# A change to a kernel

A Trainium2 kernel in Tile. Each change is traced through the code before it is run; then its result is given, and at the end why.

## The inputs

From the reference program:

~~~python
D_MODEL = 1024
BATCH = 1
SEQ = 256
DEPTH = 2
N_EVEN = (DEPTH + 1) // 2
N_ODD = DEPTH // 2
S5_WIDTH = D_MODEL // 2
S5_GROUP = 16
S5_GROUPS = S5_WIDTH // S5_GROUP
S5_STATE = 64
S5_MIN_STEP = 0.001
S5_MAX_STEP = 0.1
SB_HEAD_DIM = 64
SB_HEADS = (D_MODEL // 2) // SB_HEAD_DIM
SB_WIDTH = SB_HEADS * SB_HEAD_DIM
EVEN_IN = S5_WIDTH + 3 * SB_WIDTH
EVEN_MIX = S5_WIDTH + SB_WIDTH
FOX_HEAD_DIM = 64
FOX_HEADS = D_MODEL // FOX_HEAD_DIM
FOX_WIDTH = FOX_HEADS * FOX_HEAD_DIM
ODD_IN = 3 * FOX_WIDTH + FOX_HEADS
D_FF = 2816
N_EXPERTS = 8
TOP_K = 2
D_FF_EXPERT = 3584
Q_BLOCK = 128
RMS_EPS = 1e-6
kernel_name = "hybrid_s5_stickbreak_fox_moe"
F32 = jnp.float32
_drawn_inputs = setup_inputs
def setup_inputs(seed: int = 0) -> dict:
    key = jax.random.key(seed)
    ks = iter(jax.random.split(key, 40))
    def nrm(shape, scale):
        return jax.random.normal(next(ks), shape, F32) * scale
    def gain(shape):
        return 1.0 + 0.02 * jax.random.normal(next(ks), shape, F32)
    E, O = N_EVEN, N_ODD
    G, H, P = S5_GROUPS, S5_GROUP, S5_STATE
    n_idx = jnp.arange(P, dtype=F32)
    inp = {}
    inp["x"] = nrm((BATCH, SEQ, D_MODEL), 1.0)
    inp["ev_norm_mix"] = gain((E, D_MODEL))
    inp["ev_w_in"] = nrm((E, D_MODEL, EVEN_IN), D_MODEL ** -0.5)
    inp["s5_a_re"] = -0.5 + 0.01 * jax.random.normal(next(ks), (E, G, P), F32)
    inp["s5_a_im"] = math.pi * n_idx + 0.01 * jax.random.normal(next(ks), (E, G, P), F32)
    inp["s5_b_re"] = nrm((E, G, P, H), (2.0 * H) ** -0.5)
    inp["s5_b_im"] = nrm((E, G, P, H), (2.0 * H) ** -0.5)
    inp["s5_c_re"] = nrm((E, G, H, P), P ** -0.5)
    inp["s5_c_im"] = nrm((E, G, H, P), P ** -0.5)
    inp["s5_d"] = nrm((E, G, H), 1.0)
    inp["s5_log_step"] = jax.random.uniform(next(ks), (E, G), F32, math.log(S5_MIN_STEP), math.log(S5_MAX_STEP))
    inp["s5_w_glu"] = nrm((E, S5_WIDTH, S5_WIDTH), S5_WIDTH ** -0.5)
    inp["s5_b_glu"] = nrm((E, S5_WIDTH), 0.01)
    inp["ev_w_out"] = nrm((E, EVEN_MIX, D_MODEL), EVEN_MIX ** -0.5)
    inp["ev_norm_ffn"] = gain((E, D_MODEL))
    inp["ffn_w_gate"] = nrm((E, D_MODEL, D_FF), D_MODEL ** -0.5)
    inp["ffn_w_up"] = nrm((E, D_MODEL, D_FF), D_MODEL ** -0.5)
    inp["ffn_w_down"] = nrm((E, D_FF, D_MODEL), D_FF ** -0.5)
    inp["od_norm_mix"] = gain((O, D_MODEL))
    inp["od_w_in"] = nrm((O, D_MODEL, ODD_IN), D_MODEL ** -0.5)
    inp["fox_b_f"] = jax.random.uniform(next(ks), (O, FOX_HEADS), F32, 1.0, 6.0)
    inp["od_w_out"] = nrm((O, FOX_WIDTH, D_MODEL), FOX_WIDTH ** -0.5)
    inp["od_norm_ffn"] = gain((O, D_MODEL))
    inp["moe_w_router"] = nrm((O, D_MODEL, N_EXPERTS), D_MODEL ** -0.5)
    inp["moe_w_gate"] = nrm((O, N_EXPERTS, D_MODEL, D_FF_EXPERT), D_MODEL ** -0.5)
    inp["moe_w_up"] = nrm((O, N_EXPERTS, D_MODEL, D_FF_EXPERT), D_MODEL ** -0.5)
    inp["moe_w_down"] = nrm((O, N_EXPERTS, D_FF_EXPERT, D_MODEL), D_FF_EXPERT ** -0.5)
    inp["final_norm"] = gain((D_MODEL,))
    return inp
def setup_inputs(seed=0):
    import zlib
    import numpy as np
    out = dict(_drawn_inputs(seed))
    spreads = {}
    factors = {'s5_a_re': 64.0,
     's5_b_glu': 8.0,
     'ev_norm_ffn': 2.817,
     'od_norm_mix': 7.821,
     'final_norm': 9.704,
     'od_norm_ffn': 8.0}
    for name, (base, spread) in spreads.items():
        noise = np.random.default_rng([zlib.crc32(name.encode()), seed]).standard_normal(out[name].shape)
        drawn = base * np.exp(spread * noise) if base else spread * noise
        out[name] = __import__('jax').numpy.asarray(drawn.astype(out[name].dtype))
    for name, factor in factors.items():
        out[name] = (out[name] * factor).astype(out[name].dtype)
    return out
~~~

## The kernel

This version passes the check below. Parts that the changes do not touch are left out, as marked.

~~~python
import math
from contextlib import ExitStack
import concourse.bass as bass
import concourse.tile as tile
from concourse import mybir
from concourse._compat import with_exitstack
from concourse.bass import ds
from concourse.masks import make_identity
F32 = mybir.dt.float32
F32R = mybir.dt.float32r
I32 = mybir.dt.int32
AF = mybir.ActivationFunctionType
OP = mybir.AluOpType
AX = mybir.AxisListType
PSUM = bass.MemoryType.PSUM
P = 128
T = 256
D = 1024
KD = D // P
EPS = 1e-6
NEG = -1.0e30
SBH = 8
FXH = 16
FF = 2816
NE = 8
FFE = 3584
HALF = FFE // 2
# ... lines 28 to 33 stand in the diff
                      reason="order")
class Weights:
    def __init__(self, tc, rings, pools, ahead):
        self.nc, self.rings, self.pools, self.ahead = tc.nc, rings, pools, ahead
        self.order = lambda ins, first: issue_behind(tc, ins, first)
        self.halves, self.tiles, self.slots = [], {}, []
        self.loaded, self.done, self.taken, self.end, self.raw = 0, 0, 0, 0, 0
        self.out = {}
        self.pieces = 2
        self.behind = ()
    def add(self, load, f, n=2048, split=True):
        self.halves.append((load, f, n))
        if split:
            self.end = self.raw = len(self.halves)
    def more(self, pools):
        k = self.done % len(self.pools)
        self.pools = pools + self.pools[k:] + self.pools[:k]
        k = len(self.pools) - self.done % len(self.pools)
        self.pools = self.pools[k:] + self.pools[:k]
        self.ahead += len(pools)
    def grow(self, pool, tag, n):
        self.rings.append([pool, tag, n])
# ... lines 56 to 68 left out
    def split_one(self):
        i = self.done
        _, f, n = self.halves[i]
# ... lines 72 to 74 left out
        h, l = (pool.tile([P, 2048], F32R, name=f"{x}{i}", tag=x)[:, :n].rearrange("p (a b) -> p a b", b=f)
                for x in ("hi", "lo"))
        step = m // self.pieces
        for j in range(0, m, step):
            s = slice(j, j + step)
            ins = self.nc.scalar.copy(h[:, s], src[:, s]).ins
            ins2 = self.nc.vector.tensor_sub(l[:, s], src[:, s], h[:, s].bitcast(F32)).ins
            self.last = (ins, ins2)
# ... lines 83 to 86 left out
        self.give(i)
    def give(self, i):
        self.slots[i][2] += 1
        self.fill()
    def next(self):
        i = self.taken
        while self.done <= min(i + self.ahead, self.end - 1):
            self.split_one()
        self.taken += 1
        return self.out.pop(i)
    def take(self):
        i = self.raw
        self.raw += 1
        return i, self.tiles.pop(i)
# ... lines 101 to 103 left out
    def matmul(self, *a, **k):
        r = self.pe.matmul(*a, **k)
        self.tc.keep_in_program_order(r)
        return r
# ... lines 108 to 111 left out
class Tables:
# ... lines 113 to 117 left out
    def load(self, name):
        ins = self.act.preload_act_table_set(name).ins
        for first in self.seen or ([self.table] if self.table is not None else []):
# ... lines 121 to 132 left out
):
    nc = tc.nc
    dbg = dbg or {}
    act, vec, pool_e, pe = nc.scalar, nc.vector, nc.gpsimd, nc.tensor
# ... lines 137 to 139 left out
    const = ctx.enter_context(tc.tile_pool(name="const", bufs=1, side="left"))
    persist = ctx.enter_context(tc.tile_pool(name="persist", bufs=1, side="left"))
    ring = ctx.enter_context(tc.tile_pool(name="ring", bufs=4, side="left"))
    splits = [ctx.enter_context(tc.tile_pool(name=f"splits{i}", bufs=1, side="left")) for i in range(2)]
# ... lines 144 to 146 left out
    def bank(name):
        return ps.tile([P, 512], F32, name=name, tag="b")
    W = Weights(tc, [[ring, "w", 2]], list(splits), 1)
    def block(v, parts=1):
# ... lines 151 to 155 left out
        W.add(load, f, k * f)
# ... lines 157 to 166 left out
    def half_row(src, e, k, h):
        v = src[0, e, k * P:(k + 1) * P, h * HALF:(h + 1) * HALF]
        W.add(lambda t: in_turn(t[:, :HALF], v), HALF, split=False)
    def down_rows(e, h, b):
        v = moe_w_down[0, e, h * HALF:(h + 1) * HALF, :].rearrange("(p b) f -> p b f", b=NB)[:, b:b + 2]
        W.add(lambda t: in_turn(t.rearrange("p (b f) -> p b f", b=2), v), D, split=False)
# ... lines 173 to 191 left out
    for e in range(NE):
        for h in range(2):
            for src in (moe_w_gate, moe_w_up):
                for k in range(KD):
                    half_row(src, e, k, h)
        for h in range(2):
            for b in range(0, NB, 2):
# ... lines 199 to 205 left out
    xT = persist.tile([P, KD, T], F32, name="xT", tag="xT")
    r1 = tc.alloc_tile_pool(name="r1", bufs=1, side="right")
# ... lines 208 to 211 left out
    g0 = tc.alloc_tile_pool(name="g0", bufs=1, side="left")
    r2c = tc.alloc_tile_pool(name="r2c", bufs=1, side="right")
    r2 = tc.alloc_tile_pool(name="r2", bufs=1, side="right")
# ... lines 215 to 218 left out
    ghi = g0.tile([P, KD, T], F32R, name="ghi")
    glo = g0.tile([P, KD, T], F32R, name="glo")
# ... lines 221 to 253 left out
    def finish_tile(k, gain, src):
        vec.tensor_add(xT[:, k], xT[:, k], src)
        i1 = act.activation(ghi[:, k], xT[:, k], AF.Copy, scale=gain[:, k:k + 1]).ins
        i2 = vec.scalar_tensor_tensor(glo[:, k], xT[:, k], gain[:, k:k + 1], ghi[:, k].bitcast(F32), op0=OP.mult,
                                      op1=OP.subtract).ins
        return i1, i2
    def squares():
        for k in range(KD):
# ... lines 262 to 267 left out
    def rsqrt(src, m, r, act_fn):
        act_fn(r, src, AF.Ln, scale=1.0 / D, bias=epst)
        act_fn(r, r, AF.Exp, scale=-0.5)
        vec.tensor_scalar(m, src, 1.0 / D, EPS, op0=OP.mult, op1=OP.add)
        vec.tensor_mul(m, m, r)
        vec.tensor_mul(m, m, r)
        vec.scalar_tensor_tensor(m, m, -0.5, r, op0=OP.mult, op1=OP.mult)
        def last(o, s_):
            vec.scalar_tensor_tensor(o, r[:, s_], 1.5, m[:, s_], op0=OP.mult, op1=OP.add)
        return last
    def finish_norm(compact=False, sq=None):
        sq = sq or [ssq]
        b = bank("nrm")
        for i, s_ in enumerate(sq):
            pe.matmul(b[:, :T], ones, s_, start=i == 0, stop=i == len(sq) - 1, skip_group_check=True)
        if compact:
            for t in range(2):
                for i, s_ in enumerate(sq):
                    pe.matmul(b[:, T + t:T + t + 1], s_[:, t * P:(t + 1) * P], ones[:, 0:1], start=False,
                              stop=i == len(sq) - 1, skip_group_check=True)
        n = T + 2 if compact else T
        rt = work.tile([P, 2, T + 2], F32, name="rt", tag="rt")
        last = rsqrt(b[:, :n], rt[:, 1, :n], rt[:, 0, :n], fn)
        last(rstdB, slice(0, T))
        if compact:
            last(rstdC, slice(T, T + 2))
    def mm3(o, whi, wlo, rhi, rlo, start, stop):
        first = pe.matmul(o, whi, rhi, start=start, stop=False, skip_group_check=True).ins
        pe.matmul(o, wlo, rhi, start=False, stop=False, skip_group_check=True)
        return first, pe.matmul(o, whi, rlo, start=False, stop=stop, skip_group_check=True).ins
    def gemm_cols(outs, ks, hi, lo, rh, rl, first, last, behind=None):
        rh, rl = (r if isinstance(r, list) else [r[:, k] for k in range(r.shape[1])] for r in (rh, rl))
        for o, c0, fresh in outs:
            for i, k in enumerate(ks):
                ends = mm3(o, hi[:, i, c0:c0 + P], lo[:, i, c0:c0 + P], rh[k], rl[k],
                           start=first and fresh and i == 0, stop=last and i == len(ks) - 1)
                if behind is not None:
                    issue_behind(tc, ends[0], behind)
        return ends[1]
    def split2(hi, lo, src):
        return act.copy(hi, src).ins, vec.tensor_sub(lo, src, hi.bitcast(F32)).ins
    def run(g, n=None):
        while n is None or n > 0:
            try:
                next(g)
            except StopIteration:
                return False
            if n is not None:
                n -= 1
        return True
# ... lines 318 to 336 left out
    pool_e.affine_select(mask0, mask0, pattern=[[1, P]], compare_op=OP.is_gt, fill=NEG, base=0, channel_multiplier=-1)
# ... lines 338 to 348 left out
    def cmul(eng, o_re, o_im, a_re, a_im, b_re, b_im, t):
        eng.tensor_tensor(t[0], a_re, b_re, op=OP.mult)
        eng.tensor_tensor(t[1], a_im, b_im, op=OP.mult)
        eng.tensor_tensor(t[2], a_re, b_im, op=OP.mult)
        eng.tensor_tensor(t[3], a_im, b_re, op=OP.mult)
        eng.tensor_tensor(o_re, t[0], t[1], op=OP.subtract)
        return eng.tensor_tensor(o_im, t[2], t[3], op=OP.add).ins
# ... lines 356 to 360 left out
    def s5_small():
# ... lines 362 to 365 left out
        vec.tensor_scalar(ang[:, 1], ang[:, 0], math.pi / 2, None, op0=OP.add)
        fn(rho, ra, AF.Exp)
        fn(rho4, ra, AF.Exp, scale=4.0)
    def s5_powers():
        ARE, AIM = par[:, 16:32], par[:, 32:48]
        fn.load(SILU)
        issue_behind(tc, fn.table, W.last[0])
# ... lines 373 to 375 left out
        vec.tensor_scalar(red, ang, 1.0 / (2 * math.pi), magic, op0=OP.mult, op1=OP.add)
        vec.tensor_scalar(red, red, magic, None, op0=OP.subtract)
        vec.scalar_tensor_tensor(ang, red, -c1, ang, op0=OP.mult, op1=OP.add)
        vec.scalar_tensor_tensor(ang, red, -c2, ang, op0=OP.mult, op1=OP.add)
# ... lines 380 to 390 left out
        vec.tensor_scalar(nre, ar, -1.0, None, op0=OP.add)
# ... lines 392 to 401 left out
    def s5_tables():
# ... lines 403 to 406 left out
        yield
# ... lines 408 to 412 left out
        while m < 64:
            yield
# ... lines 415 to 424 left out
        yield
# ... lines 426 to 429 left out
    def expand(eng, o, a, m):
        eng.tensor_tensor(o, a[:, :, None, :].to_broadcast([P, 16, 2, 16]),
                          masks[:, m][:, None, :, None].to_broadcast([P, 16, 2, 16]), op=OP.mult)
    def s5_b():
# ... lines 434 to 436 left out
        yield
        for k in range(4):
# ... lines 439 to 442 left out
            yield
            if k < 3:
                cmul(pool_e, nxt[0], nxt[1], cur[0], cur[1], bc(ar, 16), bc(ai, 16), t4)
                cur, nxt = nxt, cur
                yield
    def s5_bt():
        for ri in range(2):
            for q in range(4):
# ... lines 451 to 454 left out
                yield
    def s5_c():
        cn = r2c.tile([P, 4, 16, 16], F32, name="ccn", tag="cn")
        cur, nxt = [cn[:, 0], cn[:, 1]], [cn[:, 2], cn[:, 3]]
        for ri in range(2):
# ... lines 460 to 464 left out
            for two in range(2):
                hs = slice(64 * two, 64 * two + 64)
                act.copy(cur[ri][hs], bv[hs, :, two, :])
            yield
        for tau in range(5):
# ... lines 470 to 473 left out
            yield
            if tau < 4:
                cmul(pool_e, nxt[0], nxt[1], cur[0], cur[1], bc(ar, 16), bc(ai, 16), t4)
                cur, nxt = nxt, cur
                yield
    def s5_k():
        b = bank("kk")
        for ut in range(4):
            for ri in range(2):
                for j in range(4):
                    pr = 4 * ut + j
                    pe.matmul(b[32 * j:32 * j + 32, ut * P:(ut + 1) * P],
                              B0[ri][:, pr, :], Call[ri][:, 0:4, pr, :],
                              start=ut == 0 and ri == 0, stop=ri == 1, skip_group_check=True)
# ... lines 488 to 491 left out
    xb = [bank("xt") for _ in range(KD // 2)]
    for k in range(KD):
# ... lines 494 to 496 left out
    for k in range(KD):
        o = xb[k // 2][:, (k % 2) * T:(k % 2 + 1) * T]
        act.activation(ghi[:, k], o, AF.Copy, scale=gain0[:, k:k + 1])
        vec.scalar_tensor_tensor(glo[:, k], o, gain0[:, k:k + 1], ghi[:, k].bitcast(F32), op0=OP.mult, op1=OP.subtract)
    W.rings[0][2] += 1
    W.fill()
    def first_norm():
        for k2 in range(KD // 2):
# ... lines 505 to 508 left out
        W.behind = (squared, summed)
        finish_norm(compact=True, sq=[sqs[:, 0, 0:T], sqs[:, 0, T:2 * T]])
        for k2 in range(KD // 2):
            (vec.tensor_copy if k2 % 2 else act.copy)(xT[:, 2 * k2:2 * k2 + 2], xb[k2].rearrange("p (a t) -> p a t", a=2))
    def proj(dst, scale=None, norm=None):
        bs = [bank("pj") for _ in range(2)]
        outs = [(bs[f // 2][:, (f % 2) * T:(f % 2 + 1) * T], f * P, f % 2 == 0) for f in range(4)]
        for h in range(2):
            hi, lo = W.next()
            for f in range(4):
                gemm_cols([outs[f]], [4 * h + i for i in range(4)], hi, lo, ghi, glo, h == 0, h == 1)
                if norm and h == 0 and f == 3:
                    norm()
                if h and f % 2:
                    j = f // 2
                    src = bs[j].rearrange("p (a t) -> p a t", a=2)
                    if scale is None:
                        vec.tensor_tensor(dst[:, 2 * j:2 * j + 2], src, rB2, op=OP.mult)
                    else:
                        vec.scalar_tensor_tensor(dst[:, 2 * j:2 * j + 2], src, scale, rB2, op0=OP.mult, op1=OP.mult)
                yield
    def proj_tok(dst, c0):
        bs = [bank("pv") for _ in range(2)]
        for h in range(2):
            hi, lo = W.next()
            for t in range(2):
                for i in range(4):
                    k = 4 * h + i
                    mm3(bs[t], ghi[:, k, t * P:(t + 1) * P], glo[:, k, t * P:(t + 1) * P], hi[:, i], lo[:, i],
                        start=h == 0 and i == 0, stop=h == 1 and i == 3)
                    if i % 2:
                        yield
                if h:
                    act.activation(dst[:, t, c0:c0 + 512], bs[t], AF.Copy, scale=rstdC[:, t:t + 1])
        yield
    g = proj(uT, norm=first_norm)
    run(g, 1)
    s5_powers()
    run(g, 3)
# ... lines 548 to 551 left out
    run(b_gen)
    run(tables)
    run(g)
    dump("xT", xT)
    run(c_gen)
# ... lines 557 to 562 left out
    for g in (proj(qT, 0.125), proj(kT)):
        while run(g, 2):
            run(bt_gen, 1)
    run(bt_gen)
# ... lines 567 to 570 left out
    def s5_v():
        bs = [bank(f"sv{j}") for j in range(4)]
        for j in range(4):
            for ri in range(2):
                for ut in range(4):
                    c0 = (ri * 4 + ut) * 64
                    pe.matmul(bs[j][:, c0:c0 + 64], BT[:, ri, 4 * ut + j, :], U4[:, 4 * ut + j, :],
                              start=c0 == 0, stop=True, skip_group_check=True)
        return bs
    zb, wT, av = {}, {}, {}
    def sb_scores(h):
        b = bank("z")
        zb[h] = b
        hs = slice(64 * (h % 2), 64 * (h % 2) + 64)
        j = h // 2
        pe.matmul(b[:, 0:T], kT[hs, j, 0:P], qT[hs, j, :], start=True, stop=False, skip_group_check=True)
        pe.matmul(b[:, T:T + P], kT[hs, j, P:T], qT[hs, j, P:T], start=False, stop=False, skip_group_check=True)
        pe.matmul(b.rearrange("p (a c) -> p a c", a=2)[:, :, 0:P], identr, maskr[:, None, :].to_broadcast([P, 2, P]),
                  start=False, stop=True, skip_group_check=True)
# ... lines 590 to 594 left out
        vec.scalar_tensor_tensor(sp, z, 0.0, sp, op0=OP.max, op1=OP.add)
        return sp
    def sb_weights(h, sp):
        b = zb[h]
        pe.matmul(b[:, 0:384], negtri, sp, start=False, stop=False, skip_group_check=True)
        pe.matmul(b[:, P:T], nones, sp[:, T:384], start=False, stop=True, skip_group_check=True)
# ... lines 601 to 603 left out
    def sb_values(h):
# ... lines 605 to 607 left out
        hs = slice(64 * (h % 2), 64 * (h % 2) + 64)
        vs = slice(64 * h, 64 * h + 64)
        pe.matmul(b[hs, 0:T], v_sb[:, 0, vs], wT[h][:, 0:T], start=True, stop=False, skip_group_check=True)
        pe.matmul(b[hs, P:T], v_sb[:, 1, vs], wT[h][:, T:384], start=False, stop=True, skip_group_check=True)
        if h % 2:
            out_done[:] = split2(bhi[:, h // 2], blo[:, h // 2], b[:, 0:T])
    def sb():
        sps = {}
        for i in range(SBH + 3):
# ... lines 617 to 622 left out
            yield
    sbg, pv = sb(), proj_tok(v_sb, 0)
    for i in range(3):
        run(sbg, 1)
        run(pv, 3)
    run(pv)
# ... lines 629 to 635 left out
    r3 = tc.alloc_tile_pool(name="r3", bufs=1, side="right")
# ... lines 637 to 645 left out
    def s5_kex():
        kb = s5_k()
        K3 = Kex.rearrange("p u t c -> p (u t) c")
        for j in range(4):
            js = slice(32 * j, 32 * j + 32)
            act.copy(K3[js, :, js], kb[js].rearrange("p (a h) -> p a h", h=32))
        for ut in range(4):
            vec.scalar_tensor_tensor(Kex[:, ut, 0, :], ident, dskip[:, ut:ut + 1], Kex[:, ut, 0, :], op0=OP.mult, op1=OP.add)
    Ej = [e.rearrange("p (u j) c -> p j u c", u=4) for e in E]
    def s5_scan():
        for ri in range(2):
            vec.memset(Sx[ri][:, :, :, 0:1], 0.0)
        for j in range(4):
            v = vb[j].rearrange("p (i u c) -> p i u c", i=2, c=64)
            t = [r3.tile([P, 4, 64], F32, name=f"rt{i}", tag=f"rt{i}", bufs=1) for i in range(4)]
            vec.tensor_tensor(t[0], v[:, 0], Ej[0][:, j], op=OP.mult)
            vec.tensor_tensor(t[1], v[:, 1], Ej[1][:, j], op=OP.mult)
            vec.tensor_tensor(t[2], v[:, 1], Ej[0][:, j], op=OP.mult)
            vec.tensor_tensor(t[3], v[:, 0], Ej[1][:, j], op=OP.mult)
            yield
            vec.tensor_tensor(V[0][:, j], t[0], t[1], op=OP.add)
            vec.tensor_tensor(V[1][:, j], t[2], t[3], op=OP.subtract)
            for ri in range(2):
                f = V[ri][:, j].rearrange("p u c -> p (u c)")
                vec.tensor_tensor_scan(f, d0[:, j].rearrange("p u c -> p (u c)"), f, 0.0, op0=OP.mult, op1=OP.add)
            yield
# ... lines 672 to 675 left out
            yield
    acat, scanned = [], []
    def s5_read():
        ys = []
        for y2 in range(2):
            b = bank("sy")
            for a in range(2):
                ut = 2 * y2 + a
                o = b[:, a * T:(a + 1) * T]
                pe.matmul(o, Kex[:, ut, 0, :], uT[:, ut], start=a == 0, stop=False, skip_group_check=True)
                o4 = o.rearrange("p (c r) -> p c r", r=4)
                u4 = uT[:, ut].rearrange("p (c r) -> p c r", r=4)
                for tau in range(1, 4):
                    pe.matmul(o4[:, :, tau:4], Kex[:, ut, tau, :], u4[:, :, 0:4 - tau], start=False, stop=False,
                              skip_group_check=True)
                for ri in range(2):
                    for r in range(4):
                        for j in range(4):
                            js = slice(32 * j, 32 * j + 32)
                            pe.matmul(o4[js, :, r], Call[ri][:, r + 1, 4 * ut + j, :], Sx[ri][:, j, ut, :],
                                      start=False, stop=ri == 1, skip_group_check=True)
                yield
            ys.append(b)
# ... lines 699 to 702 left out
        for y2 in range(2):
            s = slice(2 * y2, 2 * y2 + 2)
            fn(yg[:, s].rearrange("p a t -> p (a t)"), ys[y2], AF.Gelu_apprx_tanh)
            copied, _ = split2(yhi[:, s], ylo[:, s], yg[:, s])
        fn.load("sigmoid_and_others")
        issue_behind(tc, fn.table, copied)
        yield
        ahi, alo = (r3.tile([P, 4, T], F32R, name=n, tag=f"Sx{i}") for i, n in enumerate(("ahi", "alo")))
        acat.extend((ahi, alo))
        bs = [bank("gl") for _ in range(2)]
        hi, lo = W.next()
        outs = [(bs[f // 2][:, (f % 2) * T:(f % 2 + 1) * T], f * P, f % 2 == 0) for f in range(4)]
        gemm_cols(outs, range(4), hi, lo, yhi, ylo, True, True)
# ... lines 716 to 720 left out
        yield
    scan = s5_scan()
    def out_acc():
        bs = [bank("oa") for _ in range(4)]
        return bs, [(bs[d // 2][:, (d % 2) * T:(d % 2 + 1) * T], d * P, d % 2 == 0) for d in range(KD)]
    def out_b(h):
        hi, lo = W.next()
        for d in range(KD):
            gemm_cols([outs[d]], [2 * h, 2 * h + 1], hi, lo, bhi, blo, h == 0, False)
            if d % 2:
                yield
    for i in range(4):
        run(scan, 3)
        run(sbg, 1)
    run(scan)
    s5_kex()
    bs, outs = out_acc()
    ob = out_b(0)
    while run(sbg, 1):
        run(ob, 1)
    run(ob)
# ... lines 742 to 744 left out
    read = s5_read()
    run(read, 3)
    W.behind = (out_done[0], scanned[-1])
    run(out_b(1))
    run(read)
    ahi, alo, glu_done = acat
    gp = ctx.enter_context(tc.tile_pool(name="gp", bufs=1, side="left"))
    ghi, glo = (gp.tile([P, KD, T], F32R, name=n, tag=n) for n in ("ghi", "glo"))
    work = g1 = ctx.enter_context(tc.tile_pool(name="g1", bufs=1, side="left"))
# ... lines 754 to 756 left out
    W.behind = glu_done
    for h in range(2):
        hl = W.next()
        for d in range(KD):
# ... lines 761 to 772 left out
    ring2 = tc.alloc_tile_pool(name="ring2", bufs=4, side="right")
    W.grow(ring2, "w2", 4)
    splitx = tc.alloc_tile_pool(name="splitx", bufs=1, side="right")
    W.more([splitx])
    W.behind = x_done
    W.split_one()
    fn.load(EXPLN)
    issue_behind(tc, fn.table, W.last[0])
    ff = tc.alloc_tile_pool(name="ff", bufs=1, side="right")
    acc, outs = out_acc()
    hid = {}
    def ffn_side():
        b = bank("fg")
        hi, lo = W.next()
        gemm_cols([(b[:, f * T:(f + 1) * T], f * P, f == 0) for f in range(2)], range(KD), hi, lo, ghi, glo, True, True)
        return b.rearrange("p (a t) -> p a t", a=2)
    def ffn_up(p):
# ... lines 790 to 795 left out
        vec.tensor_tensor(gs, g_, rB2, op=OP.mult)
# ... lines 797 to 799 left out
        vec.tensor_tensor(us, u_, rB2, op=OP.mult)
# ... lines 801 to 805 left out
    def ffn_down(p, d, hi, lo):
        hh, hl = hid[p]
        for i in range(2):
            mm3(outs[d][0], hi[:, i, d * P:(d + 1) * P], lo[:, i, d * P:(d + 1) * P], hh[:, i], hl[:, i],
                start=p == 0 and i == 0 and d % 2 == 0, stop=p == NP - 1 and i == 1)
    for p in range(NP):
        ffn_up(p)
        W.behind = ()
        if 0 < p < NP - 1:
            hl = W.next()
            for d in range(KD):
                ffn_down(p - 1, d, *hl)
    for p in (NP - 2, NP - 1):
        hl = W.next()
        for d in range(KD):
# ... lines 821 to 831 left out
    gq = ctx.enter_context(tc.tile_pool(name="gq", bufs=1, side="left"))
    mr = tc.alloc_tile_pool(name="mr", bufs=1, side="right")
    wr = g1.tile([P, KD, NE], F32, name="wr")
    act.dma_start(wr, moe_w_router[0].rearrange("(k p) e -> p k e", p=P))
    fq, fx, fc = (tc.alloc_tile_pool(name=n, bufs=1, side="left") for n in ("fq", "fx", "fc"))
    fs = slice(96, 112)
# ... lines 838 to 843 left out
    W.behind = x_done
    hi, lo = W.next()
    for k in range(KD):
        mm3(flb[0:112, :T], hi[:, k], lo[:, k], ghi[:, k], glo[:, k], start=k == 0, stop=k == KD - 1)
# ... lines 848 to 850 left out
    def fox_gates():
        finish_norm(compact=True)
        vec.tensor_tensor(xf[fs], flb[fs, :T], rstdB[fs], op=OP.mult)
        vec.tensor_scalar(xf[fs], xf[fs], bf[fs], None, op0=OP.add)
# ... lines 855 to 857 left out
        vec.scalar_tensor_tensor(xf[fs], xf[fs], 0.0, tf[fs], op0=OP.min, op1=OP.subtract)
        vec.memset(tf[fs], 1.0)
        vec.tensor_tensor_scan(cum[fs], tf[fs], xf[fs], 0.0, op0=OP.mult, op1=OP.add)
        act.dma_start(cumd, cum[fs])
    v1 = [p_.tile([P, 2, 512], F32, name="v1", tag="v1") for p_ in (gq, fx)]
    cx = [mr.tile([P, 2, 4, T], F32R, name="cx", tag=n) for n in ("htok", "yacc")]
    chi, clo = ([cx[k // 4][:, i, k % 4] for k in range(KD)] for i in range(2))
# ... lines 865 to 874 left out
    def fox_scores(h):
        b = bank("fs")
        hs = slice(64 * (h % 2), 64 * (h % 2) + 64)
        g, j = h // 8, (h % 8) // 2
        pe.matmul(b[:, 0:P], qx[g][hs, j, 0:P], kx[g][hs, j, 0:P], start=True, stop=False, skip_group_check=True)
        pe.matmul(b[:, P:384], qx[g][hs, j, P:T], kx[g][hs, j, :], start=False, stop=True, skip_group_check=True)
        p = fx.tile([P, 384], F32, name="fp", tag="fp", bufs=4)
        st = fx.tile([P, 4], F32, name="fst", tag="fst", bufs=4)
        for t, cs in enumerate((slice(0, P), slice(P, 384))):
            vec.scalar_tensor_tensor(p[:, cs], b[:, cs], cumT[:, t, h:h + 1], CC[h // 2][:, h % 2, cs], op0=OP.subtract, op1=OP.add)
# ... lines 885 to 889 left out
    def fox_transpose(h):
        p, st = fp.pop(h)
        vec.reciprocal(st[:, 2:4], st[:, 2:4])
        for t, cs in enumerate((slice(0, P), slice(P, 384))):
            ins = (vec if h >= 12 else pool_e).tensor_scalar(p[:, cs], p[:, cs], st[:, 2 + t:3 + t], None, op0=OP.mult).ins
# ... lines 895 to 900 left out
    def fox_values(h):
# ... lines 902 to 904 left out
        hs = slice(64 * (h % 2), 64 * (h % 2) + 64)
        vs = slice(64 * (h % 8), 64 * (h % 8) + 64)
        pT = fpT.pop(h)
        pe.matmul(b[hs, 0:T], v1[h // 8][:, 0, vs], pT[:, 0:T], start=True, stop=False, skip_group_check=True)
        pe.matmul(b[hs, P:T], v1[h // 8][:, 1, vs], pT[:, T:384], start=False, stop=True, skip_group_check=True)
        if h % 2:
            valued[:] = split2(chi[h // 2], clo[h // 2], b[:, 0:T])
    def fox():
        for h in range(FXH + 3):
# ... lines 914 to 919 left out
            yield
    def qk(g):
        qk_ = (fq if g else gq).tile([P, 2, 4, T], F32, name="qk", tag="qk")
        qx[g], kx[g] = qk_[:, 0], qk_[:, 1]
        yield from proj(qx[g], -0.125, norm=fox_gates if g == 0 else None)
        yield from proj(kx[g])
    run(qk(0))
    for g in range(3):
        fox_bias(g)
    W.behind = ()
# ... lines 930 to 933 left out
    run(proj_tok(v1[0], 0))
    def fill1():
        yield from proj_tok(v1[1], 0)
        yield from qk(1)
    def out_half(h):
        hi, lo = W.next()
        for d in range(KD):
            gemm_cols([outs[d]], [2 * h, 2 * h + 1], hi, lo, chi, clo, h == 0, h == 3)
            if d % 2:
                yield
    def freed(h):
        for tag in ("hi", "lo"):
            W.grow(W.pools[(W.done + h) % 3], tag, 1)
    def freed(h):
        for tag in ("hi", "lo"):
            W.grow(W.pools[(W.done + h) % 3], tag, 1)
    def freed(h):
        for tag in ("hi", "lo"):
            W.grow(W.pools[(W.done + h) % 3], tag, 1)
    def freed(h):
        for tag in ("hi", "lo"):
            W.grow(W.pools[(W.done + h) % 3], tag, 1)
    def freed(h):
        for tag in ("hi", "lo"):
            W.grow(W.pools[(W.done + h) % 3], tag, 1)
    def fill2():
        for h in range(3):
            yield from out_half(h)
            if h:
                freed(h - 1)
    heads, fi = fox(), fill1()
    for i in range(FXH + 3):
        run(heads, 1)
        run(fi, 3 if i < 8 else 1)
        if i == 7:
            run(fi)
            for pool, tag in ((gp, "ghi"), (gp, "glo"), (gq, "qk")):
                W.grow(pool, tag, 1)
            acc, outs = out_acc()
            fi = fill2()
    run(fi)
    scratch.release()
    for pool in (fc, fx, fq):
        pool.release()
    hl = W.next()
    htok = mr.tile([P, 2, D], F32, name="htok", tag="htok")
    pos = mr.tile([P, 2, NE], F32, name="pos")
# ... lines 981 to 986 stand in the diff
    tri = me.tile([P, P], F32, name="tri", tag="y")
    xg = me.tile([P, KD, T], F32, name="xg", tag="aT")
    io8 = m0.tile([P, 2, NE], F32, name="io8")
    pool_e.iota(iof, pattern=[[1, P]], base=0, channel_multiplier=0, allow_small_or_imprecise_dtypes=True)
    pool_e.iota(io4, pattern=[[32, NG], [0, 4], [1, 32]], base=0, channel_multiplier=0,
                allow_small_or_imprecise_dtypes=True)
    pool_e.iota(io8, pattern=[[0, 2], [1, NE]], base=-NE, channel_multiplier=0, allow_small_or_imprecise_dtypes=True)
    pool_e.memset(tri, 1.0)
    pool_e.affine_select(tri, tri, pattern=[[1, P]], compare_op=OP.is_gt, fill=0.0, base=0, channel_multiplier=-1)
    router_first = tc.high_priority(offset=400)
    router_first.__enter__()
    rb = bank("rt")
    def flip(half):
        for t in range(2):
            b = bank("ht")
            for i in range(4):
                ins = pe.transpose(b[:, i * P:(i + 1) * P], xg[:, 4 * half + i, t * P:(t + 1) * P], ident).ins
                if half:
                    issue_behind(tc, ins, routed)
            act.copy(htok[:, t, half * 512:(half + 1) * 512], b)
        return ins
    def keep(t, half, behind):
# ... lines 1009 to 1013 left out
        act.copy(yacc[:, t, half * 512:(half + 1) * 512], b)
        return ins
    sq2 = g1.tile([P, 2, T + 2], F32, name="sq2", tag="rt")
    for d in range(KD):
# ... lines 1018 to 1021 left out
        for k in pair:
            if k == 0:
                sq = ssq
            elif k % 4 < 2:
# ... lines 1026 to 1032 left out
            for t in range(2):
                ts_ = slice(t * P, (t + 1) * P)
                routed = pe.matmul(rb[:, t * NE:(t + 1) * NE], xg[:, k, ts_], wr[:, k], start=t == 0 and k == 0,
                                   stop=k == KD - 1, skip_group_check=True).ins
# ... lines 1037 to 1040 left out
    yacc = mr.tile([P, 2, D], F32, name="yacc", tag="yacc")
# ... lines 1042 to 1044 left out
    l2, eq, k1, k2, both = (m0.tile([P, 2, NE], F32, name=n) for n in ("l2", "eq", "mk1", "mk2", "both"))
    mx, ix, mx2, nm = (m0.tile([P, 2], F32, name=n) for n in ("mx", "ix", "mx2", "nm"))
    rr = m0.tile([P, 2], F32, name="rr")
    def b8(a):
        return a[:, :, None].to_broadcast([P, 2, NE])
    def first_max(src, m, k):
        vec.tensor_reduce(m, src, axis=AX.X, op=OP.max)
        for t in range(2):
            vec.scalar_tensor_tensor(eq[:, t], src[:, t], m[:, t:t + 1], io8[:, t], op0=OP.is_equal, op1=OP.mult)
        vec.tensor_reduce(ix, eq, axis=AX.X, op=OP.min)
        vec.tensor_tensor(k, io8, b8(ix), op=OP.is_equal)
    first_max(lg, mx, k1)
    vec.scalar_tensor_tensor(l2, k1, -3.0e38, lg, op0=OP.mult, op1=OP.add)
# ... lines 1058 to 1061 left out
    for t in range(2):
        ins = pe.matmul(nb[:, t:t + 1], ssq[:, t * P:(t + 1) * P], ones[:, 0:1], start=t == 0, stop=True,
                        skip_group_check=True).ins
        issue_behind(tc, ins, kept)
    kept = keep(0, 1, ins)
    pb = bank("rk")
    ins = pe.matmul(pb[:, 0:NE], tri, both[:, 0], start=True, stop=True, skip_group_check=True).ins
    issue_behind(tc, ins, kept)
    pe.matmul(pb[:, NE:16], tri, both[:, 1], start=False, stop=False, skip_group_check=True)
    placed = pe.matmul(pb[:, NE:16], ones, both[:, 0], start=False, stop=True, skip_group_check=True).ins
    kept = keep(1, 0, placed)
    vec.tensor_scalar(pos, both, 1000.0, -1000.0, op0=OP.mult, op1=OP.add)
    vec.tensor_add(pos, pos, pb[:, 0:16].rearrange("p (t e) -> p t e", t=2))
    rsqrt(nb[:, 0:2], nm, rr, fn)(rstdC, slice(0, 2))
    normed = fn.seen[-1]
    def shares(behind):
        vec.tensor_sub(mx2, mx2, mx)
        vec.tensor_mul(mx2, mx2, rstdC)
        fn(mx2, mx2, AF.Exp)
        vec.tensor_scalar(mx, mx2, 1.0, None, op0=OP.add)
        vec.reciprocal(mx, mx)
        vec.tensor_mul(mx2, mx2, mx)
        vec.tensor_tensor(gw, k1, b8(mx), op=OP.mult)
        vec.tensor_tensor(l2, k2, b8(mx2), op=OP.mult)
        vec.tensor_add(gw, gw, l2)
# ... lines 1087 to 1092 stand in the diff
    if upto <= 3:
        ps.release()
        m0.release()
        mr.release()
        splitx.release()
        ring2.release()
        return
    he, seln, selT, A, aT, yd, yb = {}, {}, {}, {}, {}, {}, {}
    seq = InOrder(tc)
    banks = [(ps, "b")]
    def bank(name, k=0):
        p, tag = banks[k % len(banks)]
        return p.tile([P, 512], F32, name=name, tag=tag)
    def pick(e):
        n_ = g1.tile([P, 2, CAP], F32, name="seln", tag="sq", bufs=2)
        for t in range(2):
            ins = vec.tensor_scalar(n_[:, t], iof[:, :CAP], pos[:, t, e:e + 1], rstdC[:, t:t + 1], op0=OP.is_equal,
                                    op1=OP.mult).ins
        seln[e] = n_
        return ins
    def gather(e, half, behind=None):
        if half == 0:
            he[e] = me.tile([P, KD, CAP], F32, name="he", tag="he", bufs=2)
        b = bank("ga")
        for i in range(4):
            d = 4 * half + i
            for t in range(2):
                ins = seq.matmul(b[:, i * CAP:(i + 1) * CAP], htok[:, t, d * P:(d + 1) * P], seln[e][:, t],
                                start=i == 0 and t == 0, stop=t == 1, skip_group_check=True).ins
                if behind is not None:
                    issue_behind(tc, ins, behind)
        act.copy(he[e][:, 4 * half:4 * half + 4].rearrange("p i s -> p (i s)"), b[:, :4 * CAP])
        return ins
    def back(e):
        s4 = gq.tile([P, 2, NG * P], F32, name="sel4", tag="v1")
        selT[e] = me.tile([P, 2, NG, P], F32R, name="selT", tag="selT")
        for t in range(2):
            vec.tensor_scalar(s4[:, t], io4.rearrange("p g j s -> p (g j s)"), pos[:, t, e:e + 1], None, op0=OP.is_equal)
        for t in range(2):
            b = bank("sT")
            for g in range(NG):
# ... lines 1134 to 1189 stand in the diff
            for h in range(2):
                v = ring.tile([P, 2048], F32, name="rw", tag="w").rearrange("p (k f) -> p k f", f=view)
                nc.sync.dma_start(v, src[:, h * n:(h + 1) * n])
                yield h, v
        n_, s_ = (me.tile([P, 2, P], F32, name=n, tag=tag) for n, tag in (("rseln", "selT"), ("rsel", "y")))
        for t in range(2):
            at = pos[:, t, ds(e, 1)]
            vec.tensor_scalar(n_[:, t], iof, at, rstdC[:, t:t + 1], op0=OP.is_equal, op1=OP.mult)
            vec.tensor_scalar(s_[:, t], iof, at, None, op0=OP.is_equal)
        h_ = me.tile([P, KD, P], F32, name="rh", tag="A")
        for half in range(2):
            b = bank("ga")
            for i in range(4):
                d = 4 * half + i
                for t in range(2):
                    pe.matmul(b[:, i * P:(i + 1) * P], htok[:, t, d * P:(d + 1) * P], n_[:, t],
                              start=i == 0 and t == 0, stop=t == 1, skip_group_check=True)
            act.copy(h_[:, 4 * half:4 * half + 4].rearrange("p i s -> p (i s)"), b)
        b = bank("sT")
        for t in range(2):
            pe.transpose(b[:, t * P:(t + 1) * P], s_[:, t], ident)
        sT = me.tile([P, 2, P], F32, name="rsT", tag="he", bufs=2)
        act.copy(sT.rearrange("p t s -> p (t s)"), b[:, :T])
        ys = [bank("yb", 1) for _ in range(2)]
        for cc in range(FFE // 512):
            bs = []
            for src in (moe_w_gate, moe_w_up):
                b = bank("rg", 2)
                v = src[0, ds(e, 1), :, cc * 512:(cc + 1) * 512].rearrange("o (k p) f -> p (o k) f", p=P)
                for h, w in part(v, 512):
                    for i in range(4):
                        pe.matmul(b, h_[:, 4 * h + i], w[:, i], start=h == 0 and i == 0, stop=h == 1 and i == 3,
                                  skip_group_check=True)
                bs.append(b)
            a_ = me.tile([P, 2, 512], F32, name="ra", tag="aT")
            act.activation(a_[:, 0], bs[0], AF.Silu)
            vec.tensor_mul(a_[:, 0], bs[1], a_[:, 0])
# ... lines 1227 to 1231 left out
            for h, w in part(v, 1024):
                for q in range(2):
                    for n in range(2):
                        k = 2 * h + q
                        pe.matmul(ys[n], a_[:, 1, k * P:(k + 1) * P], w[:, q, n * 512:(n + 1) * 512],
                                  start=cc == 0 and k == 0, stop=cc == FFE // 512 - 1 and k == 3, skip_group_check=True)
        y = ring.tile([P, 2, 512], F32, name="ry", tag="w")
        for n in range(2):
            act.copy(y[:, n], ys[n])
        for n in range(2):
            for t in range(2):
                b = bank("cb")
                pe.matmul(b, sT[:, t], y[:, n], start=True, stop=True)
                o = yacc[:, t, n * 512:(n + 1) * 512]
                vec.scalar_tensor_tensor(o, b, gw[:, t, ds(e, 1)], o, op0=OP.mult, op1=OP.add)
    picked = pick(0)
    gathered = gather(0, 0, kept)
    gathered = gather(0, 1, gathered)
    keep(1, 1, gathered)
    W.grow(persist, "xT", 1)
    router_first.__exit__(None, None, None)
    shares(gathered)
# ... lines 1254 to 1299 stand in the diff
    for t in range(2):
        vec.reciprocal(s1[:, t:t + 1], s1[:, t:t + 1])
        vec.scalar_tensor_tensor(yg[:, t, :512], yacc[:, t, :512], s1[:, t:t + 1], gf[:, :512], op0=OP.mult, op1=OP.mult)
        act.activation(yg[:, t, 512:], yg[:, t, 512:], AF.Copy, scale=s1[:, t:t + 1])
        for h in range(2):
            (act if h else nc.sync).dma_start(out[0, t * P:(t + 1) * P, h * 512:(h + 1) * 512],
                                              yg[:, t, h * 512:(h + 1) * 512])
    most = nc.values_load(cmax[0:1, 0:1], min_val=0, max_val=T)
    for first, n in ((CAP, CAP), (CAP + P, P)):
        with tc.If(most > first):
            vec.tensor_scalar(pos, pos, -float(n), None, op0=OP.add)
            with tc.For_i(0, NE, 1) as e:
                rest(e)
    with tc.If(most > CAP):
        gf = ring.tile([P, D], F32, name="gf", tag="w")
        nc.sync.dma_start(gf, final_norm.rearrange("(o d) -> o d", o=1).to_broadcast([P, D]))
        for t in range(2):
            o_ = htok[:, t]
            s1 = me.tile([P, 1], F32, name="s2", bufs=2)
            act.activation(o_, yacc[:, t], AF.Square, accum_out=s1)
            act.activation(s1, s1, AF.Sqrt, scale=1.0 / D, bias=epst)
            vec.reciprocal(s1, s1)
            vec.scalar_tensor_tensor(o_, yacc[:, t], s1, gf, op0=OP.mult, op1=OP.mult)
            nc.sync.dma_start(out[0, t * P:(t + 1) * P, :], o_)
    for p, _ in reversed(banks):
        p.release()
    mr.release()
# ... lines 1327 to 1333 left out
def kernel(**inputs):
# ... lines 1335 to 1351 left out
    return r.results[0]["out_0_dram"]
~~~

## The check

Each version is built for the chip and then run in the instruction-level simulator with its race detector on. The run must end, and the outputs must be finite and agree with the reference within bounds. A version can fail by a data race, a semaphore race, a deadlock, NaN or inf, wrong values, a read of memory that it has not written, or a refusal by the build. The simulator fills memory that was never written with NaN and refuses most reads of bytes that still belong to an earlier tile. Tile gives a tile its slot at its first write; tiles of one tag take their slots in the order in which the code first writes them, while other ready work may be reordered; a deadlock over slots is found when the kernel is built. The race detector takes semaphore waits and drains, with what follows from them, as order. Queue order serves between TensorE's matmuls and transposes, except in the row-tile case below; on another engine it does not order a compute instruction's write after an earlier compute instruction's read, whatever the distance. It also counts as data races, when nothing orders them, two engines on one PSUM bank and 32-partition quadrant, reads included; two matmuls from different row tiles of one tiling mode into one bank and quadrant; and two Pool instructions in which different Q7 cores both read or both write the same 16 partitions, the cores being counted from each operand's start partition. A wait on an engine's compute instruction covers its earlier compute instructions. Most reads of SBUF or PSUM bytes last written under another tensor's name are refused, padding included.

## Change 1, to the kernel above

~~~diff
--- before.py
+++ after.py
@@ -28,6 +28,8 @@
 CW = HALF // 4
 NB = CW // 32
 NG = 3
+FEW = 2
+ORDER = (FEW,) + tuple(range(FEW))
 CAP = 32 * NG
 def issue_behind(tc, ins, first):
     tc.add_manual_dep(ins, first.name, mybir.DependencyInfo(mybir.DependencyClass.NoSync, mybir.DependencyReason.DATA),
@@ -981,6 +983,7 @@
     gw = mr.tile([P, 2, NE], F32, name="gw")
     iof = mr.tile([P, P], F32, name="iof")
     cmax = mr.tile([P, 1], I32, name="cmax")
+    full = mr.tile([P, NE], I32, name="full")
     io4 = mr.tile([P, NG, 4, 32], F32, name="io4")
     me = ctx.enter_context(tc.tile_pool(name="me", bufs=1, side="left"))
     m0 = tc.alloc_tile_pool(name="m0", bufs=1, side="right")
@@ -1087,6 +1090,7 @@
         cb_ = bank("cn")
         for t in range(2):
             issue_behind(tc, pe.matmul(cb_[:, 0:NE], ones, both[:, t], start=t == 0, stop=t == 1).ins, behind)
+        vec.tensor_scalar(full, cb_[:, 0:NE], float(32 * FEW), None, op0=OP.is_gt)
         vec.tensor_reduce(cmax, cb_[:, 0:NE], axis=AX.X, op=OP.max)
         fn.load(SILU)
     dump("htok", htok)
@@ -1134,56 +1138,72 @@
                 seq.transpose(b[:, g * P:(g + 1) * P], s4[:, t, g * P:(g + 1) * P], ident)
             act.copy(selT[e][:, t].rearrange("p g s -> p (g s)"), b[:, :NG * P])
             yield
+    def arms(e, part):
+        if more[e] is None:
+            part(NG)
+            return
+        for case in tc.Switch({mybir.EngineType.PE: more[e]}, 2):
+            part(NG if case else FEW)
     def side(e):
-        bs = [bank("gu", 2) for _ in range(NG)]
-        yield bs
-        for k in range(KD):
-            i, w = W.take()
-            for g in range(NG):
-                for j in range(4):
-                    seq.matmul(bs[g][32 * j:32 * j + 32, :CW], he[e][:, k, 32 * g:32 * g + 32], w[:, j * CW:(j + 1) * CW],
-                              start=k == 0, stop=k == KD - 1, skip_group_check=True)
+        bs = dict((g, bank("gu", 2)) for g in ORDER)
+        vec.memset(bs[FEW][:, :CW], 0.0)
+        ws = [W.take() for _ in range(KD)]
+        def part(n):
+            for k in range(KD):
+                for g in range(n):
+                    for j in range(4):
+                        seq.matmul(bs[g][32 * j:32 * j + 32, :CW], he[e][:, k, 32 * g:32 * g + 32],
+                                   ws[k][1][:, j * CW:(j + 1) * CW], start=k == 0, stop=k == KD - 1,
+                                   skip_group_check=True)
+        arms(e, part)
+        for i, _ in ws:
             W.give(i)
-            yield
+        return bs
     def turn(e, g, h, bank_):
         m = me.tile([P, CW], F32, name="M", tag="M")
         vec.tensor_mul(m.rearrange("p (b c) -> p c b", c=32), bank_[:, :CW].rearrange("p (c b) -> p c b", b=NB),
                        A[e][:, g].rearrange("p (c b) -> p c b", b=NB))
         vec.transpose(aT[e][:, g, h], m)
-    def down(e):
-        ys = [bank("yb", 1) for _ in range(2)]
-        yd[e] = [ys[0][:, 0:256], ys[0][:, 256:512], ys[1][:, 0:256]]
-        for h in range(2):
-            for b in range(0, NB, 2):
-                s, w = W.take()
-                w = w.rearrange("p (b f) -> p b f", b=2)
-                for bb in range(2):
-                    for g in range(NG):
-                        for q in range(4):
-                            qs = slice(32 * q, 32 * q + 32)
-                            seq.matmul(yd[e][g][qs], aT[e][:, g, h, 32 * (b + bb):32 * (b + bb) + 32],
-                                       w[:, bb, q * 256:(q + 1) * 256], start=h + b + bb == 0 and g % 2 == 0,
-                                       stop=h == 1 and b + bb == NB - 1, skip_group_check=True)
-                W.give(s)
-                yield
+    def down(e, h):
+        if h == 0:
+            yd[e] = [bank("yb", 1) for _ in range(2)]
+            vec.memset(yd[e][1][:, 0:256], 0.0)
+        ys = yd[e]
+        ws = [W.take() for _ in range(0, NB, 2)]
+        def part(n):
+            for b in range(NB):
+                w = ws[b // 2][1].rearrange("p (b f) -> p b f", b=2)[:, b % 2]
+                for g in range(n):
+                    for q in range(4):
+                        qs = slice(32 * q, 32 * q + 32)
+                        seq.matmul(ys[g // 2][qs, g % 2 * 256:g % 2 * 256 + 256], aT[e][:, g, h, 32 * b:32 * b + 32],
+                                   w[:, q * 256:(q + 1) * 256], start=h + b == 0 and g % 2 == 0,
+                                   stop=h == 1 and b == NB - 1, skip_group_check=True)
+        arms(e, part)
+        for i, _ in ws:
+            W.give(i)
+    def results(e):
+        ys = yd[e]
         y = me.tile([P, 2, NG * 256], F32R, name="y", tag="y")
         for i, b in enumerate(ys):
             n = 512 - 256 * i
             act.copy(y[:, 0, 512 * i:512 * i + n], b[:, :n])
             vec.tensor_sub(y[:, 1, 512 * i:512 * i + n], b[:, :n], y[:, 0, 512 * i:512 * i + n].bitcast(F32))
         yb[e] = y
-        yield
-    def combine(e, t, kinds=(1, 0, 1, 0)):
-        bs = [bank("cb", k) for k in kinds]
-        for g in range(NG):
-            for part in range(2):
-                for q in range(4):
-                    qs = slice(32 * q, 32 * q + 32)
-                    seq.matmul(bs[q][:, 0:256], selT[e][qs, t, g], yb[e][qs, part, g * 256:(g + 1) * 256],
-                               start=g == 0 and part == 0, stop=g == NG - 1 and part == 1, skip_group_check=True)
-        for q in range(4):
-            o = yacc[:, t, q * 256:(q + 1) * 256]
-            vec.scalar_tensor_tensor(o, bs[q][:, 0:256], gw[:, t, e:e + 1], o, op0=OP.mult, op1=OP.add)
+    def combine(e):
+        bs = [[bank("cb", k) for k in kinds] for kinds in ((2, 2, 2, 2), (1, 0, 1, 0))]
+        for t in range(2):
+            for g in range(NG):
+                for lo in range(2):
+                    for q in range(4):
+                        qs = slice(32 * q, 32 * q + 32)
+                        seq.matmul(bs[t][q][:, 0:256], selT[e][qs, t, g], yb[e][qs, lo, g * 256:(g + 1) * 256],
+                                   start=g == 0 and lo == 0, stop=g == NG - 1 and lo == 1, skip_group_check=True)
+        for t in range(2):
+            for q in range(4):
+                o = yacc[:, t, q * 256:(q + 1) * 256]
+                vec.scalar_tensor_tensor(o, bs[t][q][:, 0:256], gw[:, t, e:e + 1], o, op0=OP.mult, op1=OP.add)
+            yield
     def rest(e):
         def part(src, view):
             n = 2048 // view
@@ -1254,46 +1274,42 @@
     m0.release()
     ps.release()
     banks = [(tc.alloc_tile_pool(name=n, bufs=b, space=PSUM), n) for n, b in (("pm", 2), ("py", 2), ("pg", 4))]
+    more = [None] * NE
     for e in range(NE):
         aT[e] = me.tile([P, NG, 2, CW], F32, name="aT", tag="aT")
         for h in range(2):
             A[e] = me.tile([P, NG, CW], F32, name="A", tag="A")
-            gate = side(e)
-            bg = next(gate)
-            for k in range(KD):
-                run(gate, 1)
-                if h == 0 and e and k in (1, 3):
-                    combine(e - 1, k // 2)
-            for g in range(NG):
+            bg = side(e)
+            if e + h == 0:
+                _, more = nc.values_load_multi_w_load_instructions(full[0:1, 0:NE], engines=(mybir.EngineType.PE,),
+                                                                   min_val=0, max_val=1)
+            for g in ORDER:
                 fn(A[e][:, g], bg[g][:, :CW], AF.Silu)
-            up = side(e)
-            bu = next(up)
+            bu = side(e)
             if h == 0:
-                sel = back(e)
-            for k in range(KD):
-                run(up, 1)
-                if h == 0 and k in (2, 4):
-                    run(sel, 1)
-                if h == 1 and e + 1 < NE:
-                    if k == 0:
-                        pick(e + 1)
-                    if k in (2, 4):
-                        gather(e + 1, k // 2 - 1)
-            for g in range(NG):
+                run(back(e))
+            elif e + 1 < NE:
+                pick(e + 1)
+            for g in ORDER:
                 turn(e, g, h, bu[g])
-        dn = down(e)
-        run(dn, NB)
-        if e == NE - 1:
+        for h in range(2):
+            down(e, h)
+        results(e)
+        if e + 1 < NE:
+            gather(e + 1, 0)
+            gather(e + 1, 1)
+            run(combine(e))
+        else:
             fn.load("sqrt_and_others")
-        run(dn)
     e = NE - 1
     gf = ring.tile([P, D], F32, name="gf", tag="w")
     yg = ring.tile([P, 2, D], F32, name="yg", tag="w")
     sq = ring.tile([P, D], F32, name="sqf", tag="w")
     nc.sync.dma_start(gf, final_norm.rearrange("(o d) -> o d", o=1).to_broadcast([P, D]))
     s1 = me.tile([P, 2], F32, name="s1")
+    last = combine(e)
     for t in range(2):
-        combine(e, t, (2, 2, 2, 2) if t else (1, 0, 1, 0))
+        run(last, 1)
         act.activation(sq, yacc[:, t], AF.Square, accum_out=s1[:, t:t + 1])
         pool_e.tensor_mul(yg[:, t, 512:], yacc[:, t, 512:], gf[:, 512:])
         fn(s1[:, t:t + 1], s1[:, t:t + 1], AF.Sqrt, scale=1.0 / D, bias=epst)
~~~

### Trace

1. The hunks, in order.
- `FEW = 2`, `ORDER = (2, 0, 1)`.
- `full`, I32 `[P, NE]` in `mr`, 32 bytes per partition.
- `shares` writes `full` from PSUM bank `cb_`.
- `arms` adds a `tc.Switch` keyed on TensorE. `side` allocates 3 "gu" banks, memsets `bs[2]`, takes 8 weight tiles at once. `down(e, h)` takes 7 at once and memsets `yd[e][1]`. `results` is split off. `combine` becomes a generator with 8 banks allocated up front.
- Main loop: `more` loaded after the first `side`; `gather(e + 1)` and `combine(e)` move behind `results(e)`.
- Tail: `last = combine(e)` stepped once per `t`.

2. Constants. `HALF = 1792`, `CW = 448`, `NB = 14`, `CAP = 96`. `range(0, NB, 2)` gives 7 tiles, and `ws[b // 2]` runs 0..6 for b = 0..13. One expert takes 32 + 14 tiles in the sequence gate h0, up h0, gate h1, up h1, down h0, down h1, which is the registration sequence of `half_row` and `down_rows`.

3. `full`. `tensor_scalar(full, cb_[:, 0:NE], 64.0, None, op0=OP.is_gt)`: one PSUM input, SBUF output, VectorE; its neighbour `tensor_reduce(cmax, cb_...)` is on the same engine, so no two engines read the bank. The lhsT `ones` puts the counts on all partitions. `shares(gathered)` precedes the load of `full[0:1, 0:NE]`. Values are 0 or 1, inside `max_val=1`. With 512 assignments over 8 experts the mean count is 64, so both arms are likely to run.

4. Are enough weight slots live? Inside a Switch all 8 tiles of a side must be resident together. Raw slots visible in the code: `ring` "w" 2 + 1 = 3, `W.grow(ring2, "w2", 4)`, `ghi`, `glo`, `qk` one each, `freed(0)` and `freed(1)` two each, `W.grow(persist, "xT", 1)`: 3 + 4 + 3 + 4 + 1 = 15, at least 8. `side` gives its 8 back before the next take; `down` gives its 7. `fill` stands in lines 56 to 68, left out. `W.take` pops `self.tiles.pop(i)`, and with 15 slots refilled at each `give` eight entries exist. First trip: the xT slot needs `keep(1, 1)`, traced earlier, so it frees.

5. PSUM slots: pm 2 (k=0), py 2 (k=1), pg 4 (k=2). Trip e=0, h=0: gate writes 3 pg tiles, first-write order g=2 (memset), 0, 1, matching `ORDER`. The up side needs 3 more with 1 free: its g=2 takes the fourth slot; g=0 and g=1 need the gate's banks, released by the Silu reads traced ahead of the up side on ScalarE, outside any arm. At h=1 the gate's banks wait on `turn`, also traced earlier. `down` takes both py. `results` frees them. `gather(e + 1)` cycles pm twice; `combine` takes 4 pg, 2 py, 2 pm, total 8, all predecessors already read in trace order. No cycle forms.

6. SBUF tags. `A` (one slot) at h=1 waits for `turn` of h=0. `selT[e]` is written in `back(e)` after `combine(e - 1)` has been traced whole. `y` in `results(e)` follows the same combine. `he` has 2 slots; `he[e + 1]` is written after all four sides of e. `seln` has 2. Each predecessor is released by earlier-traced readers.

7. Short arm, `part(2)`: who writes group 2? Gate bank 2 holds the memset 0.0 over `[:, :CW]`, all 128 partitions; Silu(0) = 0; up bank 2 is 0; `turn` gives `aT[:, 2, h] = 0`. `ys[1][:, 0:256]` holds the memset, and `results` reads exactly `b[:, :256]` for i=1 (n = 512 − 256). `ys[0][:, :512]` is written by g=0 and g=1. With count ≤ 64, positions are ≤ 63, so the group-2 selector is 0 and multiplies finite zeros. Every read has a writer under its own name.

8. Long arm over a memset bank. In `side`, k=0 has `start=True` per quadrant j and overwrites the zeros. In `down`, b=0, h=0: g=0 starts `ys[0]`, g=1 finds clear bits in columns 256:512, g=2 starts `ys[1]`. The Trainium skill, "PSUM — Partial Sum Buffer", states that a first matmul clears bits over bank × written quadrants and that VectorE writes leave bits alone; both fit here. h=1 accumulates with `start=False`. Could h=0 take the short arm and h=1 the long? Both read `more[e]`, one value, so no. For e=0 the first gate runs `part(NG)` unconditionally, then Silu of real values times up bank 0 gives 0 in the short arm; finite.

9. Memset against neighbours. The memset on `bs[2]` waits for the slot's release (ScalarE Silu or VectorE `turn`, or combine's VectorE reads), and the matmul onto it is a write-after-write on the same tile that Tile tracks. The matmul sits in an arm that only TensorE keys on. How `tc.Switch` places waits and balances TensorE's increments between a 96-matmul and a 64-matmul arm is not printed, and the Trainium skill does not say. In the short arm `bs[2]` has only the memset as writer, for the gate side a direct VectorE to ScalarE dependency.

10. `combine` row tiles. For one t, q selects row tile `qs` and bank `bs[t][q]`: four row tiles, four banks. t=0 uses pg, t=1 py and pm; eight live tiles never share a bank. Does a bank switch row tile on reuse? Each reuse passes through a release after the ScalarE or VectorE read, which waited on the tile's writes. Next gate writes with K=128 follow that release too. The start is g=0, lo=0 per bank.

11. Moved work. `pick(e + 1)` at h=1 precedes `gather(e + 1, 0)`; `he[e + 1]` is complete before `side(e + 1)`. All eight experts are combined: 0..6 in the loop, 7 in the tail. Tail: the first `run(last, 1)` issues all matmuls and the t=0 updates, the second the t=1 updates, each ahead of `activation(sq, yacc[:, t], Square)`. The `more` name is bound before `arms` first runs, and `_, more =` rebinds it in the enclosing scope that `arms` reads.

12. Pool release. `full` lives in `mr`, released at the end; `cb_` belongs to `ps`, read before `ps.release()`. The `rest` path is unchanged and still keyed on `cmax`. The table load for Sqrt now follows `results(7)`, after the last Silu of the expert loop in trace order.

13. Weighing. No printed line yields a fault: the skipped group is zero-filled at every read, slot counts close (15 ≥ 8, 8 banks of 8), the accumulation flags fit both arms. The residual risk is the Switch: a slot deadlock or refusal at build from `bs[0]`, `bs[1]` first written inside an arm, then a race at arm edges. The riskiest new access is the read of group 2 in the short arm, closed by `vec.memset(bs[FEW][:, :CW], 0.0)` and `vec.memset(yd[e][1][:, 0:256], 0.0)`. The version is expected to pass.

Verdict before the run: it passes the check (chance of passing: 62 in 100).

### Result

The version passed the check. It also gave the right result on a Trainium2 chip.

## Why change 1 passed

A near version read memory that it had not written, or went out of bounds:

~~~text
RuntimeError: Attempt to read data for psum tensor gu_5622 (id: 157) accessed memory that's potentially conflicting with
  - gu_5430 (line 1108, id: 153)
~~~

From that version to this one:

~~~diff
--- before.py
+++ after.py
@@ -30,4 +30,5 @@
 NG = 3
 FEW = 2
+ORDER = (FEW,) + tuple(range(FEW))
 CAP = 32 * NG
 def issue_behind(tc, ins, first):
@@ -1145,5 +1146,6 @@
             part(NG if case else FEW)
     def side(e):
-        bs = [bank("gu", 2) for _ in range(NG)]
+        bs = dict((g, bank("gu", 2)) for g in ORDER)
+        vec.memset(bs[FEW][:, :CW], 0.0)
         ws = [W.take() for _ in range(KD)]
         def part(n):
@@ -1166,4 +1168,5 @@
         if h == 0:
             yd[e] = [bank("yb", 1) for _ in range(2)]
+            vec.memset(yd[e][1][:, 0:256], 0.0)
         ys = yd[e]
         ws = [W.take() for _ in range(0, NB, 2)]
@@ -1190,13 +1193,11 @@
     def combine(e):
         bs = [[bank("cb", k) for k in kinds] for kinds in ((2, 2, 2, 2), (1, 0, 1, 0))]
-        def part(n):
-            for t in range(2):
-                for g in range(n):
-                    for lo in range(2):
-                        for q in range(4):
-                            qs = slice(32 * q, 32 * q + 32)
-                            seq.matmul(bs[t][q][:, 0:256], selT[e][qs, t, g], yb[e][qs, lo, g * 256:(g + 1) * 256],
-                                       start=g == 0 and lo == 0, stop=g == n - 1 and lo == 1, skip_group_check=True)
-        arms(e, part)
+        for t in range(2):
+            for g in range(NG):
+                for lo in range(2):
+                    for q in range(4):
+                        qs = slice(32 * q, 32 * q + 32)
+                        seq.matmul(bs[t][q][:, 0:256], selT[e][qs, t, g], yb[e][qs, lo, g * 256:(g + 1) * 256],
+                                   start=g == 0 and lo == 0, stop=g == NG - 1 and lo == 1, skip_group_check=True)
         for t in range(2):
             for q in range(4):
@@ -1283,5 +1284,5 @@
                 _, more = nc.values_load_multi_w_load_instructions(full[0:1, 0:NE], engines=(mybir.EngineType.PE,),
                                                                    min_val=0, max_val=1)
-            for g in range(NG):
+            for g in ORDER:
                 fn(A[e][:, g], bg[g][:, :CW], AF.Silu)
             bu = side(e)
@@ -1290,5 +1291,5 @@
             elif e + 1 < NE:
                 pick(e + 1)
-            for g in range(NG):
+            for g in ORDER:
                 turn(e, g, h, bu[g])
         for h in range(2):
~~~

The exposed place is the short arm. When an expert's flag in `full` is 0, `arms` runs `part(FEW)` and TensorE writes groups 0 and 1 only. The readers outside the Switch still take all three groups: `fn(A[e][:, g], bg[g][:, :CW], AF.Silu)`, `turn(e, g, h, bu[g])`, and `results` with `b[:, :n]`, n = 256, on `ys[1]`.

The near version lacked `vec.memset(bs[FEW][:, :CW], 0.0)`, so in that arm its group-2 "gu" tile had no writer while its slot held an earlier tile's bytes. The message fits this: a read of `gu_5622` conflicts with `gu_5430`, though it names neither the group nor the arm. The rule, that most reads of bytes still belonging to an earlier tile are refused, comes from the message and the check. The reader is likely the group-2 Silu or `turn`; the message does not name it. In the kernel before the change all `NG` groups were always written by matmuls.

The memset covers 128 partitions by 448 columns under the tile's own name. `vec.memset(yd[e][1][:, 0:256], 0.0)` does the same for the down bank; no run of a version lacking only that line is shown. In the long arm the first matmul with `start` overwrites the zeros, as the Trainium skill, "PSUM — Partial Sum Buffer", states. The chip run gave the right result.

The trace in hindsight. Step 7 decided it by naming the two memsets as the writers of group 2 in the short arm. Step 5 is false in "`gather(e + 1)` cycles pm twice": `gather(e + 1, 0)` and `gather(e + 1, 1)` take one "ga" bank each, two tiles in two slots, one pass. Step 4's total of 15 slots adds up from printed lines, but its claim that eight entries exist at each take rested on `fill`, which stands in left-out lines. Steps 9 and 13 left open how `tc.Switch` places waits and whether tiles first written inside an arm build; the pass shows that neither does harm in this version: no refusal, no slot deadlock, no race reported, and a right result on the chip.

To carry over. When a change lets a runtime branch skip the matmuls that fill a PSUM tile, list every reader of that tile outside the branch and find a write under the tile's own name that covers the read range on the skipping arm.
